# A change to a kernel

A Trainium2 kernel in raw Bass. Each change is traced through the code before it is run; then its result is given, and at the end why.

## The inputs

From the reference program:

~~~python
D_MODEL = 1024
BATCH = 1
SEQ = 256
DEPTH = 2
HEAD_DIM = 64
MIX_WIDTH = D_MODEL
N_HEADS_A = (MIX_WIDTH // 2) // (2 * HEAD_DIM)
DV_A = 2 * HEAD_DIM
N_HEADS_B = (MIX_WIDTH // 2) // HEAD_DIM
DILATED_PATTERNS = ((128, 1), (512, 4), (2048, 16))
N_HEADS_C = (MIX_WIDTH // 2) // HEAD_DIM
MOBA_BLOCK = 256
MOBA_TOPK = 3
MOBA_Q_CHUNK = 16
N_HEADS_D = (MIX_WIDTH // 2) // HEAD_DIM
FORGET_BIAS_INIT = 4.0
Q_BLOCK = 128
NUM_BUCKETS = 32
MAX_DISTANCE = 128
N_BIAS_HEADS = max(N_HEADS_A + N_HEADS_B, N_HEADS_C)
D_FF = -(-8 * D_MODEL // (3 * 256)) * 256
LN_EPS = 1e-5
DEEPNORM_ALPHA = (2 * DEPTH) ** 0.25
DEEPNORM_BETA = (8 * DEPTH) ** -0.25
ATTN_SCALE = HEAD_DIM ** -0.5
AB_SIZES = [N_HEADS_A * 2 * HEAD_DIM, N_HEADS_A * 2 * HEAD_DIM, N_HEADS_A * DV_A,
            N_HEADS_B * HEAD_DIM, N_HEADS_B * HEAD_DIM, N_HEADS_B * HEAD_DIM]
CD_SIZES = [N_HEADS_C * HEAD_DIM] * 3 + [N_HEADS_D * HEAD_DIM] * 3 + [N_HEADS_D]
IN_AB = sum(AB_SIZES)
NA_KH = 8
def setup_inputs(seed=0):
    out = dict(first_inputs(seed))
    for name, value in second_inputs(seed + 1).items():
        if name != "x":
            out[name + "_2"] = value
    return out
def setup_inputs(seed=0):
    import zlib
    import numpy as np
    out = dict(_drawn_inputs(seed))
    spreads = {}
    factors = {'b_ada': 3.955,
     'diff_subln_g': 8.0,
     'forget_b': 32.056,
     'b_ada_2': 2.797,
     'norm_g_2': 8.0,
     'qk_norm_g_2': 8.0,
     'na_rpb_2': 8.0,
     'wa_sink_2': 8.0}
    for name, (base, spread) in spreads.items():
        noise = np.random.default_rng([zlib.crc32(name.encode()), seed]).standard_normal(out[name].shape)
        drawn = base * np.exp(spread * noise) if base else spread * noise
        out[name] = jnp.asarray(drawn.astype(out[name].dtype))
    for name, factor in factors.items():
        out[name] = (out[name] * factor).astype(out[name].dtype)
    return out
~~~

## The kernel

This version passes the check below. Parts that the changes do not touch are left out, as marked.

~~~python
from contextlib import ExitStack
import numpy as np
import concourse.bass as bass
from concourse import mybir
F32 = mybir.dt.float32
F32R = mybir.dt.float32r
ALU = mybir.AluOpType
ACT = mybir.ActivationFunctionType
AX = mybir.AxisListType
P = 128
D = 1024
NT = D // P
T = 256
DFF = 2816
NF = DFF // P
DEPTH = 2
HD = 64
# ... lines 18 to 20 left out
SPLIT = 4
RAW = 4
ALPHA = (2 * DEPTH) ** 0.25
# ... lines 24 to 37 left out
def shape_constants():
# ... lines 39 to 42 left out
    half = np.arange(P) // HD
# ... lines 44 to 86 left out
class Tally:
    def __init__(self, sem, credit=0):
        self.sem, self.total, self.credit = sem, credit, credit
    def take(self, n):
        at = self.total
        self.total += n
        return at
# ... lines 94 to 104 left out
def each(eng, lo, hi, unroll, body, chain=None, links=0):
    for s in range(lo, hi):
        body(At(None, s, 1, 1))
class Chain:
    def __init__(self, eng, sem):
        self.eng, self.sem, self.k, self.reg, self.per = eng, sem, 0, None, 0
# ... lines 111 to 119 left out
    def wait(self, k):
        self.eng.wait_ge(self.sem, self.reg * self.per + k if self.reg is not None else k)
    def link(self, ins):
        self.wait(self.mark(ins))
class Chunk:
    def __init__(self, n, kind, weight, k0, kt, c0, cw, order):
        self.n, self.kind, self.weight = n, kind, weight
        self.k0, self.kt, self.c0, self.cw, self.order = k0, kt, c0, cw, order
        self.pieces = []
class Piece:
    def __init__(self, g, chunk, k0, kt):
        self.g, self.chunk, self.k0, self.kt = g, chunk, k0, kt
class Stage:
    def __init__(self, kind, *, ada=None, bias=None, bias_in=None, chunks=None, diff=None,
                 first=None, gain=None, gain_b=None, gate=None, groups=None, h_wait=None, half=None, hidden=None,
                 hi=None, host=None, items=None, koff=None, ktile=None, last_ln=None, layer=None, hosted=None,
# ... lines 136 to 142 stand in the diff
        self.hi, self.host, self.items, self.koff, self.ktile = hi, host, items, koff, ktile
        self.last_ln, self.layer, self.hosted, self.mm, self.n = last_ln, layer, hosted, mm, n
        self.name, self.nblk, self.need, self.normed, self.o_wait, self.out = name, nblk, need, normed, o_wait, out
        self.pairs, self.q_in, self.qoff, self.qtile, self.ready = pairs, q_in, qoff, qtile, ready
        self.rmm, self.ro, self.root, self.rows, self.sums, self.scale = rmm, ro, root, rows, sums, scale
# ... lines 148 to 154 stand in the diff
class Item:
    def __init__(self, what, chunk, grp, host, n):
        self.what, self.chunk, self.grp, self.host, self.n = what, chunk, grp, host, n
class Rows:
    def __init__(self, chunks, host, grp):
        self.chunks, self.host, self.grp = chunks, host, grp
class Half:
    def __init__(self, n, p, qt, nb, q, k, qoff, koff, vblk, vcol, vw, vrow, bias, sink, diff, out):
        self.n, self.p, self.qt, self.nb, self.q, self.k = n, p, qt, nb, q, k
        self.qoff, self.koff, self.vblk, self.vcol, self.vw, self.vrow = qoff, koff, vblk, vcol, vw, vrow
# ... lines 165 to 167 left out
class Step:
    def __init__(self, g, u, host, gg, ug, more=None):
        self.g, self.u, self.host, self.gg, self.ug, self.more = g, u, host, gg, ug, more
# ... lines 171 to 174 left out
def _build(nc, ctx, a, c, out):
    def sem(name):
        return ctx.enter_context(nc.semaphore(name))
    def sb(name, shape, dt=F32):
        return ctx.enter_context(nc.sbuf_tensor(name, shape, dt))
    X = sb("X", [P, NT, 2 * T])
# ... lines 181 to 185 left out
    T1 = sb("tmp1", [P, 2, 2 * T])
    T2 = sb("tmp2", [P, 2, 2 * T])
    RB = sb("rstd", [P, 2 * T])
    ident = sb("ident", [P, P])
    ones = sb("ones", [P, P])
    head_sum = sb("head_sum", [P, 32])
    rotate = sb("rotate", [P, P])
    SILU_C = sb("silu_c", [P, 24])
    C_COLS = sb("c_cols", [P, 24])
    B1 = sb("b_ada_cols", [P, 2, 48])
    B2 = sb("b_ada2_cols", [P, 2, 72])
    G_COLS = sb("gain_cols", [P, 112])
    E_COLS = sb("head_gain_cols", [P, 9])
    AD = [sb("ada0", [P, 48, 1]), sb("ada1", [P, 48, 1]), sb("ada2", [P, 72, 2]), sb("ada3", [P, 72, 2])]
    GS = sb("gain_scale", [P, NT, 2])
    ACC = sb("ada_partial", [P, 2, 2, AW])
    EPS = sb("eps", [P, 2])
    SINK = sb("sink", [P, 16])
    LAM = sb("lam", [P, 8])
    FB = sb("forget_bias", [8, 1])
    FH = sb("forget_hi", [P, KC, 8], F32R)
    FL = sb("forget_lo", [P, KC, 8], F32R)
    NSINK = sb("neg_sink", [P, 16])
    MX = sb("min_part", [P, 4])
    NM = sb("neg_max", [P, 4])
    ZERO = sb("zero_bias", [P, 1])
# ... lines 212 to 217 stand in the diff
        size = 4 * int(np.prod(shape[1:]))
        if at is None:
            at = used["at"]
            used["at"] = at + (size + 31) // 32 * 32
        return nc.alloc_sbuf_tensor_at(name, shape, dt, offset=at)
    AH = region("hidden_hi", [P, NF, 2 * T], F32R)
    AL = region("hidden_lo", [P, NF, 2 * T], F32R)
    used["at"] = base
# ... lines 226 to 231 left out
    o_at = used["at"]
# ... lines 233 to 239 left out
    assert used["at"] <= nc.sbuf_usable_end and base + 2 * NF * 2 * T * 4 <= nc.sbuf_usable_end
    used["at"] = base
    XIN = region("x_rows", [P, 2, D])
    ROWS = [region(f"rows{k}", [n, P]) for k, n in enumerate((120, 72, 72, 112, 9))]
# ... lines 244 to 256 left out
    SQUARES = [T1[:, 0, :], T1[:, 1, :], T2[:, 0, :], T2[:, 1, :]]
# ... lines 258 to 265 left out
    BANK = [ctx.enter_context(nc.psum_tensor(f"bank{b}", [P, 512], F32)) for b in range(8)]
    PAIR = [(BANK[0], BANK[1]), (BANK[2], BANK[3])]
    B_T, B_STAT, B_ADA = (BANK[4], BANK[5]), BANK[6], BANK[7]
# ... lines 269 to 275 left out
    piece_used = Tally(sem("piece_used"), SPLIT)
    ada_used, ada_sum, ada_out = sem("ada_used"), sem("ada_sum"), sem("ada_out")
    ev_act, ev_dve = Tally(sem("evac_act"), 2), Tally(sem("evac_dve"), 2)
    const_in, rows_in, setup_mm = sem("const_in"), sem("rows_in"), sem("setup_mm")
    tokens_in = sem("tokens_in")
    cond_in, ctx_in, ctx_mm, ctx_done = sem("cond_in"), sem("ctx_in"), sem("ctx_turned"), sem("ctx_done")
    TURN_BANKS = (3, 4, 5, 6)
    setup_act, t5_rows, region_free = sem("x_turned"), sem("t5_rows_ready"), sem("lambda_done")
    skew_out, skew_src, na_out = sem("skew_out"), sem("skew_src"), sem("na_out")
    silu_done, cols_done = sem("silu_done"), sem("cols_done")
    lam_sum, lam_exp = sem("lambda_sums"), sem("lambda_exp")
# ... lines 287 to 295 stand in the diff
    fg_x, fg_abs, fg_exp = sem("forget_logit"), sem("forget_abs"), sem("forget_exp")
    fg_cum, fg_sel = sem("forget_cum"), sem("forget_select")
    fg_in, fg_hi, fg_lo, fg_mm = sem("forget_in"), sem("forget_hi_done"), sem("forget_lo_done"), sem("forget_logits")
    qn_sq, qn_sums, qn_root = Tally(sem("qknorm_sq")), Tally(sem("qknorm_sums")), Tally(sem("qknorm_root"))
    qn_rstd, qn_mm, qn_read = Tally(sem("qknorm_rstd")), Tally(sem("qknorm_mm")), Tally(sem("qknorm_read"), 2)
    spread_in = sem("spread_in")
    scores, nmax = Tally(sem("scores")), Tally(sem("neg_max_ready"))
    exp_done, sink_done = Tally(sem("exp_done"), 4), Tally(sem("sink_exp_done"))
    scaled, probs = Tally(sem("row_scale_ready")), Tally(sem("probs_ready"))
    second = Tally(sem("second_map_scaled"))
    turned, copied = Tally(sem("probs_turned")), Tally(sem("turned_copied"), 2)
    pv_done, o_done = Tally(sem("pv_done")), Tally(sem("o_done"), 2)
# ... lines 308 to 310 left out
    credited = [piece_used, ev_act, ev_dve, h_ready, act32, stat_mm, act_ready,
                 exp_done, copied, o_done, qn_read]
    CHUNKS, PIECES, GROUPS, ADA = [], [], [], []
    W = {"ada": [a["w_ada"][0], a["w_ada"][1], a["w_ada_2"][0], a["w_ada_2"][1]]}
# ... lines 315 to 317 left out
    def chunk(kind, w, k0, kt, c0, cw=CW, order=None):
        ch = Chunk(len(CHUNKS), kind, w, k0, kt, c0, cw, order)
# ... lines 320 to 341 left out
        ch = chunk("a", view(W["ada"][m]), AK * (k % AG), AK, AW * (k // AG), AW, order=(m, k // AG))
# ... lines 343 to 361 left out
        return QB[:, t, :] if t < 8 else KB[:, t - 8, :]
    def place(t):
        r = [r for r in range(4) if t in ROUNDS[r]][0]
        return r, ROUNDS[r].index(t)
    def item_tiles(it):
        kind = it.what[0]
        return [12] if kind == "kv" else [(0 if kind == "q" else 8) + it.what[1] + j for j in range(2)] \
# ... lines 369 to 375 stand in the diff
        add("ada", chunks=[ada_chunk() for _ in range(n)], hosted=len(ADA))
    def need(ada, last):
        n = sum(ADA_CHUNKS[:ada]) + D // CW * (last + 1)
        assert n <= len(ADA), (n, len(ADA))
        return n // AG
    def mod(kind, ada, shift, scale, n, gain=None, gain_b=None, last_ln=False):
        s = add(kind, ada=ada, shift=shift, scale=scale, n=n, gain=gain, gain_b=gain_b, last_ln=last_ln,
                need=None if last_ln else need(ada, max(shift, scale)))
        if kind != "mod":
            s.x = x_ready.total
            s.stat_in, s.stat = stat_in.take(8), stat_mm.take(8)
            s.rstd = rstd_sq.take(1)
            if kind == "rms":
                s.quarters, s.spread, s.copied = rstd_in.take(1), rstd_mm.take(4), rstd_cp.take(2)
            if kind == "ln":
                s.mean, s.cen = mean_mm.take(1), centred.take(8)
        if kind == "ln":
            s.x_out = x_ready.take(1)
        if not last_ln:
            s.src = mod_src.take(8) if kind != "mod" else None
            s.hi, s.h = mod_hi.take(8), h_ready.take(8)
            s.xn = x_norm.take(8) if kind == "ln" else None
    def ffn(w_in, w_out, n, ada, gate, half, hosted, first, bare=(), twice=()):
        steps, host = [], hosted
        for s in range(NF // 2):
            g = chunk("g", view(w_in), 0, KC, CW * s)
            a1 = ada_chunk() if host and s not in bare and len(ADA) < sum(ADA_CHUNKS) else None
            u = chunk("g", view(w_in), 0, KC, DFF + CW * s)
            more = ada_chunk() if s in twice else None
            steps.append(Step(g=g, u=u, host=a1, gg=group("act"), ug=group("dve"), more=more))
        done = len(ADA) if steps[-1].host is None and host else None
        add("ffn_in", hosted=done, n=n, steps=steps, silu=silu_g.take(11), a32=act32.take(11), hi=act_hi.take(11),
            ready=act_ready.take(11), host=host)
        groups = []
        for m in range(4):
            cs = [chunk("g", view(w_out), k, min(KC, NF - k), CW * m) for k in range(0, NF, KC)]
            groups.append(Rows(chunks=cs, host=ada_chunk() if steps[-1].host and m < 3 else None,
# ... lines 413 to 426 stand in the diff
        for c0, what in items:
            if what[0] == "forget":
                st.items.append(Item(what=what, chunk=None, grp=None, host=None, n=n))
            else:
                ch = chunk("g", view(w), 0, KC, c0)
                host = ada_chunk() if len(st.items) < hosted else None
                st.items.append(Item(what=what, chunk=ch, grp=group("act"), host=host,
                                     n=q_n if what[0] == "q" else n))
        st.done = ev_act.total
        if layer >= 2:
            st.sq, st.sums, st.root, st.rstd = qn_sq.take(13), qn_sums.take(13), qn_root.take(4), qn_rstd.take(4)
            st.rows = {t: q_n if t < 8 else n for t in range(13)}
            st.mm, st.take = {}, {}
            for at in sorted(QK_AT):
                for what in QK_AT[at]:
                    if what[0] in ("spread", "rope", "dup"):
                        st.mm[what], st.take[what] = qn_mm.take(1), qn_read.take(1)
            st.bias_in = bias_in.total + 16 * 34
        st.hosted = len(ADA)
        state.update(q_in=st.done, normed=None, hosted=st.hosted)
    def heads(qtile, ktile, vcol, out, bias, sink=None, diff=False, nblk=lambda qt: 4, qoff=0, koff=0, vblk=0,
              vrow=640, vw=P):
        return [Half(n=0, p=p, qt=qt, nb=nblk(qt), q=qtile(p), k=ktile(p), qoff=qoff, koff=koff, vblk=vblk,
                     vcol=vcol(p), vw=vw, vrow=vrow, bias=bias and (lambda hh, p=p, qt=qt: bias(p, hh, qt)),
                     sink=None if sink is None else sink(p), diff=diff, out=out(p))
                for p in range(4) for qt in range(2)]
    def attention(halves, sub=None):
        s = add("attn", halves=halves, sub=sub, **state)
        s.bias_in = bias_in.total
# ... lines 456 to 472 left out
    def causal_heads(q, k, vcol, out_tile, bias, diff=False):
# ... lines 474 to 506 left out
    for l in range(DEPTH):
        last = l == DEPTH - 1
# ... lines 509 to 518 left out
        halves = heads(lambda p: p, lambda p: p, lambda p: P * p, lambda p: p,
# ... lines 520 to 522 left out
        if not last:
            one = dict(nblk=lambda qt: 2, qoff=T, koff=T, vblk=2, bias=None)
# ... lines 525 to 542 left out
        ch = p.chunk
# ... lines 544 to 548 left out
    def ahead(at, f, split, late):
        p = f(at.u)
        if p.g + SPLIT >= len(PIECES):
            return
        if PIECES[p.g + SPLIT].chunk.n - p.chunk.n > RAW:
            late.append(p.g + SPLIT)
        else:
            split(at, lambda s: PIECES[f(s).g + SPLIT])
    def wait_slot(eng, at, f):
        if f(at.u).n < RAW:
            return
        before = lambda s: CHUNKS[f(s).n - RAW]
        if before(at.u).kind == "g":
            wait_split(eng, at, lambda s: before(s).pieces[-2])
            if at.reg is not None:
                eng.sem_inc(sp_waited, 1)
            wait_split(eng, at, lambda s: before(s).pieces[-1])
        else:
            eng.wait_ge(ada_used, at(lambda s: before(s).raw_order + 1))
# ... lines 568 to 577 left out
    def _(sp):
# ... lines 579 to 597 left out
        def bias(s, part, parts):
# ... lines 599 to 611 left out
            else:
                tiles, row = [], NA_ROWS * NA_WIDTH
                for q in range(4):
                    half, qt = q % 2, q // 2
# ... lines 616 to 625 left out
            for dst, src in tiles[len(tiles) * part // parts:len(tiles) * (part + 1) // parts]:
                sp.dma_start(dst, src).then_inc(bias_in.sem, 16)
        for s, after in zip(PLAN, PLAN[1:] + [None]):
# ... lines 629 to 652 left out
    def _(pool):
        chain = Chain(pool, pool_chain)
# ... lines 655 to 681 left out
        def ffn_in(s):
            def step(at):
                t = at(lambda k: 2 * k)
                pool.wait_ge(act_hi.sem, at(lambda k: s.hi + k + 1))
                pool.tensor_tensor(AL[:, bass.ds(t, 2), 0:s.n], T2[:, :, 0:s.n],
                                   AH[:, bass.ds(t, 2), 0:s.n].bitcast(F32), ALU.subtract
                                   ).then_inc(act_ready.sem, 1)
# ... lines 689 to 712 left out
    def _(pe):
        closed, one = {"at": 0}, At(None, 0, 1, 1)
        def mm(o, w, x, start, stop):
            return pe.matmul(o, w, x, start=start, stop=stop, skip_group_check=True)
# ... lines 717 to 720 left out
        def ada(at, f):
            close(f(at.u).raw_order)
# ... lines 723 to 737 left out
        def wait_bank(at, f):
            g = f(at.u)
            if g.n >= 2:
                before = lambda s: GROUPS[f(s).n - 2]
                pe.wait_ge(before(at.u).tally.sem, at(lambda s: before(s).done))
        def features(at, f, grp, kt_all, k_base, xh, xl, n, width=2, left=None, ready=None, hook=None):
            ch = f(at.u)
            for i, pc in enumerate(ch.pieces):
                wait_split(pe, at, lambda s: f(s).pieces[i])
# ... lines 747 to 772 left out
        def modulated(last):
            return lambda kk: pe.wait_ge(h_ready.sem, last - NT + kk + 1)
        def qk_norm(s, i, j):
            for what in QK_AT.get((i, j), ()):
# ... lines 777 to 785 left out
                elif kind in ("spread", "rope", "dup"):
                    pe.wait_ge(qn_read.sem, s.take[what] - 1)
# ... lines 788 to 794 left out
                    elif kind == "rope":
                        pe.wait_ge(qn_read.sem, s.take["spread", t] + 1)
                        ins = mm(o[:, 0:T], rotate[:, :], qk_tile(t)[:, 0:T], True, True)
                    else:
                        pe.wait_ge(qn_read.sem, s.take["rope", 12] + 1)
                        ins = mm(o[:, :], dup[t][:, :], KB[:, 4, :], True, True)
                    ins.then_inc(qn_mm.sem, 1)
        def qkv(s):
            for i, it in enumerate(s.items):
                ch, grp = it.chunk, it.grp
                ready = modulated(s.ready) if it is s.items[0] else None
# ... lines 806 to 813 left out
                wait_bank(one, lambda _: grp)
                pair = PAIR[grp.n % 2]
# ... lines 816 to 841 left out
        def proj(s, norm):
            xh, xl, kt = (AH, AL, NF) if s.hidden else (HH, HL, NT)
            if not s.hidden:
                pe.wait_ge(o_done.sem, s.ready)
            def hidden(kk):
                if kk % 2 == 0:
                    pe.wait_ge(act_ready.sem, s.ready - NF // 2 + kk // 2 + 1)
            def two(at):
                for b in range(2):
                    grp = lambda k: s.groups[2 * k + b]
                    wait_bank(at, lambda k: grp(k).grp)
                    for j in range(len(grp(0).chunks)):
                        features(at, lambda k: grp(k).chunks[j], grp(at.u).grp, kt, KC * j, xh, xl, s.n,
                                 ready=hidden if s.hidden and at.u == 0 and b == 0 else None)
# ... lines 856 to 863 left out
        def setup():
# ... lines 865 to 874 left out
            mm(BANK[2][0:N_T5, 0:BIAS_L], TABLE[:, :], ONEHOT[:, :], True, True).then_inc(setup_mm, 1)
        def turn_tokens():
            pe.wait_ge(tokens_in, 16)
            for k, b in enumerate(TURN_BANKS):
# ... lines 879 to 883 left out
        def context():
            pe.wait_ge(ctx_in, 32)
            for f in range(NT):
                for q in range(2):
                    ins = pe.transpose(BANK[f // 2][:, T * (f % 2) + P * q:T * (f % 2) + P * q + P],
                                       X[:, 4 * q + f // 2, T + P * (f % 2):T + P * (f % 2) + P], ident[:, :])
            ins.then_inc(ctx_mm, 1)
        def sums(s, m, done=None):
            for t in (2 * m, 2 * m + 1):
# ... lines 893 to 898 stand in the diff
                elif s.kind == "rms":
                    squares(s, t, B_STAT)
        def squares(s, t, bank):
            pe.wait_ge(stat_in.sem, s.stat_in + t + 1)
# ... lines 903 to 913 stand in the diff
            for q in range(4):
                mm(BANK[q][:, 0:w], ones[32 * q:32 * q + 1, :], RB[32 * q:32 * q + 1, 0:w], True, True
                   ).then_inc(rstd_mm.sem, 1)
        def busy(n):
# ... lines 918 to 940 stand in the diff
                for _ in range(n if h.nb < 4 and h.vrow == D and not after_sub else 0):
                    mm(B_T[h.cp % 2][:, 0:P], ident[:, :], ones[:, :], True, True)
            def score(h):
                nk, at = P * h.nb, h.qoff + P * h.qt
                forget = h in FORGET
                if h is FORGET[0]:
# ... lines 947 to 950 left out
                for hh in range(2):
                    half = slice(HD * hh, HD * hh + HD)
                    ins = mm(o[hh][:, 0:nk], QB[half, h.q, at:at + P], KB[half, h.k, h.koff:h.koff + nk], True,
# ... lines 954 to 956 left out
                if forget:
                    sel = [NEGSEL[hh][:, 2 * h.p + hh, :] for hh in range(2)]
                    for hh in range(2):
                        mm(o[hh][:, 0:nk], sel[hh], NCUM[hh][:, 0:nk], False, False)
                    for b in range(h.nb):
                        for hh in range(2):
                            ins = mm(o[hh][:, P * b:P * b + P], CUM[hh][:, P * h.qt:P * h.qt + P], sel[hh], False,
# ... lines 964 to 966 left out
            def turn(h):
                for k in range(h.slots):
                    bank = B_T[h.cp % 2 if k == 0 else (h.cp + 1) % 2]
# ... lines 970 to 978 left out
            def values(h, pair):
                vb = VB[:, 0:4 * 640 if h.vrow == 640 else 2 * h.vrow].rearrange("p (b n) -> p b n", n=h.vrow)
                pe.wait_ge(copied.sem, h.cp + h.slots)
                if h.qt == 0:
                    pe.wait_ge(o_done.sem, h.o - 1)
# ... lines 984 to 992 left out
            def sub_sums():
                for j in range(2):
                    pe.wait_ge(sub_sq, j + 1)
                    pe.wait_ge(copied.sem, s.sub_cp + j - 1)
                    mm(B_T[(s.sub_cp + j) % 2][:, :], ones[:, :], T1[:, j, :], True, True).then_inc(sub_mm, 1)
# ... lines 998 to 1014 left out
        def finish(s):
            pe.wait_ge(x_ready.sem, s.x)
# ... lines 1017 to 1021 left out
        for before, s, after in zip([None] + PLAN, PLAN, PLAN[1:] + [None]):
# ... lines 1023 to 1043 left out
    def _(act):
        chain = Chain(act, act_chain)
        late = list(range(SPLIT))
        one = At(None, 0, 1, 1)
        def split(at, f):
# ... lines 1049 to 1058 left out
        def used(at, f):
            act.wait_ge(piece_used.sem, at(lambda s: f(s).g + SPLIT + 1))
        def rows(dst, src):
            act.dma_start(dst, src).then_inc(rows_in, 16)
        def setup():
# ... lines 1064 to 1085 left out
            for k, b in enumerate(TURN_BANKS):
                act.wait_ge(setup_mm, 4 + k)
                act.activation(X[:, 2 * k:2 * k + 2, 0:T], BANK[b][:, :].rearrange("p (t n) -> p t n", t=2),
                               ACT.Copy).then_inc(setup_act, 1)
        def lambdas():
            act.wait_ge(lam_sum, 1)
            act.activation(LAM[:, 2:4], LAM[:, 0:2], ACT.Exp).then_inc(lam_exp, 1)
            act.wait_ge(fg_in, 16)
            act.activation(FH[:, :, :], FRAW[:, :, :], ACT.Copy).then_inc(fg_hi, 1)
        def context():
            act.wait_ge(ctx_mm, 1)
            for b in range(4):
                act.activation(X[:, 2 * b:2 * b + 2, T:2 * T], BANK[b][:, :].rearrange("p (t n) -> p t n", t=2),
# ... lines 1099 to 1114 stand in the diff
            act.wait_ge(stat_mm.sem, s.stat + NT)
            bank, eps = (B_T[0], EPS[:, 0:1]) if s.kind == "ln" else (B_STAT, EPS[:, 1:2])
            w = s.n if s.kind == "ln" else s.n // 4
            act.activation(RB[:, 0:w], bank[:, 0:w], ACT.Sqrt, bias=eps, scale=1.0 / D).then_inc(rstd_sq.sem, 1)
            if s.kind == "rms":
                act.wait_ge(rstd_mm.sem, s.spread + 4)
                for q in (2, 3):
                    act.activation(RB[:, w * q:w * q + w], BANK[q][:, 0:w], ACT.Copy).then_inc(rstd_cp.sem, 1)
        def modulate(s):
            act.wait_ge(ada_out, s.need)
            ad = AD[s.ada]
            for t in range(NT):
                src = NORM_TILE[t % 4] if s.kind == "rms" else NORM_HALF[t % 4]
                if s.kind != "mod":
                    act.wait_ge(mod_src.sem, s.src + t + 1)
                for v in range(s.n // T):
                    cols, sh = slice(v * T, v * T + T), ad[:, 8 * s.shift + t, v:v + 1]
                    if s.kind == "rms":
                        ins = act.activation(HH[:, t, cols], src[:, cols], ACT.Identity, bias=sh)
                    elif s.kind == "ln":
                        ins = act.activation(HH[:, t, cols], src[:, cols], ACT.Identity, bias=GS[:, t, 1:2],
                                             scale=GS[:, t, 0:1])
                    else:
                        ins = act.activation(HH[:, t, cols], X[:, t, cols], ACT.Identity, bias=sh,
                                             scale=ad[:, 8 * s.scale + t, v:v + 1])
# ... lines 1140 to 1144 left out
            if s.kind == "ln":
                act.wait_ge(x_norm.sem, s.xn + NT)
        def qk_squares(s, it):
            pair = PAIR[it.grp.n % 2]
            for j, t in enumerate(item_tiles(it)):
# ... lines 1150 to 1152 left out
                act.activation(SQUARES[k][:, 0:w], pair[j][:, 0:w], ACT.Square).then_inc(qn_sq.sem, 1)
        def qk_roots(s, i, j):
            for kind, r in QK_AT.get((i, j), ()):
                if kind == "sums":
                    rows = slice(0, 32 * len(ROUNDS[r]))
                    act.wait_ge(qn_sums.sem, s.sums + ROUND_END[r])
                    if r:
                        act.wait_ge(qn_mm.sem, s.mm["spread", ROUNDS[r - 1][-1]] + 1)
                    act.activation(RB[rows, :], B_STAT[rows, :], ACT.Sqrt, bias=EPS[rows, 1:2], scale=1.0 / HD
                                   ).then_inc(qn_root.sem, 1)
        def qkv(s):
            if s.layer == 0:
                act.wait_ge(skew_out, 48)
            for i, it in enumerate(s.items):
                if it.what[0] == "forget":
                    forget_logs()
                    continue
                for j, p in enumerate(it.chunk.pieces):
# ... lines 1171 to 1176 stand in the diff
                    dst, t = (QB if kind == "q" else KB), it.what[1]
                    for j in range(2):
                        ins = act.activation(dst[:, t + j, 0:n], pair[j][:, 0:n], ACT.Copy,
                                             scale=-SCALE if s.first and kind == "q" else 1.0)
                elif kind == "v":
                    row = D if s.first else 640
                    v = VB[:, 0:n // P * row].rearrange("p (b n) -> p b n", n=row)
                    for j in range(n // T):
                        ins = act.activation(v[:, 2 * j:2 * j + 2, it.what[1]:it.what[1] + CW],
                                             pair[j][:, :].rearrange("p (b n) -> p b n", b=2), ACT.Copy)
                else:
                    v = VB[:, :].rearrange("p (b n) -> p b n", n=640)
                    act.activation(KB[:, 4, :], pair[0][:, :], ACT.Copy)
                    ins = act.activation(v[:, :, 512:640], pair[1][:, :].rearrange("p (b n) -> p b n", b=4),
                                         ACT.Copy)
                if s.layer >= 2:
                    qk_squares(s, it)
# ... lines 1194 to 1196 left out
        def ffn_in(s):
            n = s.n
            def hidden_hi(at):
                t = at(lambda k: 2 * k)
                wait_apart(act, act32.sem, at(lambda k: s.a32 + k + 1), act_waited)
                act.activation(AH[:, bass.ds(t, 2), 0:n], T2[:, :, 0:n], ACT.Copy).then_inc(act_hi.sem, 1)
            def step(at):
                gg = s.steps[at.u].gg
                for i in range(KC // PIECE):
                    ahead(at, lambda k: s.steps[k].g.pieces[i], split, late)
                used(at, lambda k: s.steps[k].g.pieces[-1])
                act.wait_ge(act32.sem, at(lambda k: s.a32 + k))
                act.activation(T1[:, 0, 0:n], PAIR[gg.n % 2][0][:, 0:n], ACT.Silu)
                act.activation(T1[:, 1, 0:n], PAIR[gg.n % 2][1][:, 0:n], ACT.Silu).then_inc(silu_g.sem, 1)
                act.wait_ge(silu_g.sem, at(lambda k: s.silu + k + 1))
                act.sem_inc(ev_act.sem, 1)
                for i in range(KC // PIECE):
                    ahead(at, lambda k: s.steps[k].u.pieces[i], split, late)
                hidden_hi(at)
            each(act, 0, 10, unroll(s), step)
# ... lines 1217 to 1222 stand in the diff
                    if m and ch is g.chunks[0]:
                        squares(norm, m - 1, s.groups[m - 1].grp.done)
        def forget_logs():
            act.wait_ge(fg_mm, 1)
            act.activation(FD, B_STAT[0:8, 0:T], ACT.Identity, bias=FB[:, 0:1]).then_inc(fg_x, 1)
            act.wait_ge(fg_abs, 1)
            chain.link(act.activation(FD_ABS, FD_ABS, ACT.Exp, scale=-1.0))
            act.activation(FD_ABS, FD_ABS, ACT.Ln, bias=1.0).then_inc(fg_exp, 1)
        def attn(s):
            hs = s.halves
            def exp(h):
                first = 2 * (h.n % 2)
                act.wait_ge(nmax.sem, h.mx + 1)
                if h.sink is not None:
                    act.wait_ge(nmax.sem, h.mx + 2)
                if h.n >= 2:
                    before = hs[h.n - 2]
                    act.wait_ge(turned.sem, before.tu + before.slots)
                for hh in range(2) if h.sink is not None else ():
                    act.activation(ES[:, first + hh:first + hh + 1], SINK[:, h.sink + hh:h.sink + hh + 1], ACT.Exp,
                                   bias=NM[:, first + hh:first + hh + 1]).then_inc(sink_done.sem, 1)
                for hh in range(2):
                    j, nk = first + hh, P * h.nb
                    act.wait_ge(nmax.sem, h.mx + hh + 1)
                    act.activation(PR[:, j, 0:nk], BANK[j][:, 0:nk], ACT.Exp, bias=NM[:, j:j + 1], scale=-1.0,
                                   accum_out=RS[:, j:j + 1]).then_inc(exp_done.sem, 1)
            def copy(h):
                for k in range(h.slots):
# ... lines 1251 to 1256 left out
                    bank = B_T[(h.cp + k) % 2]
                    act.activation(PT[:, slot % 4, 0:nb, :], bank[:, 0:P * nb].rearrange("p (b n) -> p b n", n=P),
                                   ACT.Copy).then_inc(copied.sem, 1)
            def sub_squares():
                for j in range(2):
                    act.wait_ge(o_done.sem, hs[4 * j + 3].o + 1)
# ... lines 1263 to 1281 left out
        for before, s, after in zip([None] + PLAN, PLAN, PLAN[1:] + [None]):
# ... lines 1283 to 1306 left out
    def _(dve):
        chain = Chain(dve, dve_chain)
        late = list(range(SPLIT))
        closed = {"read": 0, "acc": [0, 0]}
        one = At(None, 0, 1, 1)
        def split(at, f):
# ... lines 1313 to 1317 left out
        def used(at, f):
            dve.wait_ge(piece_used.sem, at(lambda s: f(s).g + SPLIT + 1))
        def ada(at, f, part=0, parts=1):
            ch = f(at.u)
            g, first = ch.raw_order // AG, ch.raw_order % AG * AK
            if part == 0:
                if first and g > closed["read"]:
                    close(ch.raw_order)
                wait_landed(dve, at, f)
                if first == 0 and g >= 2:
                    dve.wait_ge(ada_sum, g - 1)
            w, nv = raw_ap(ch.n, AK, AW), vectors(ch)
            for k in range(AK * part // parts, AK * (part + 1) // parts):
                for v in range(nv):
                    acc = ACC[:, g % 2, v, :]
                    i = first + k if ch.order[0] < 2 else 8 + 2 * (first + k) + v
                    if first + k == 0:
                        ins = dve.tensor_scalar(acc, w[:, k, :], SILU_C[:, i:i + 1], None, ALU.mult)
                    else:
                        chain.wait(closed["acc"][v])
                        ins = dve.scalar_tensor_tensor(out=acc, in0=w[:, k, :], scalar=SILU_C[:, i:i + 1], in1=acc,
                                                       op0=ALU.mult, op1=ALU.add)
                    closed["acc"][v] = chain.mark(ins)
            if part == parts - 1:
                chain.wait(closed["acc"][nv - 1])
                dve.sem_inc(ada_used, 1)
        def ahead_of(at, f, host=None, hook=None):
            n = len(f(at.u).pieces)
            for i in range(n):
                ahead(at, lambda k: f(k).pieces[i], split, late)
                if host:
                    ada(at, host, i, n)
                if hook:
                    hook(i)
# ... lines 1352 to 1378 left out
        def parameters():
# ... lines 1380 to 1395 left out
            dve.scalar_tensor_tensor(out=T5ROW[:, :], in0=BANK[2][0:N_T5, 0:BIAS_L], scalar=-1.0, in1=T5MASK[:, :],
                                     op0=ALU.mult, op1=ALU.add).then_inc(t5_rows, 1)
            dve.wait_ge(t5_rows, 1)
        def lambdas():
            pairs = LROW[:, :, :].rearrange("p (a b) d -> p a b d", b=2)
            chain.link(dve.tensor_tensor(LPROD[:, :, :], pairs[:, :, 0, :], pairs[:, :, 1, :], ALU.mult))
            dve.tensor_reduce(LAM[:, 0:2], LPROD[:, :, :], AX.X, ALU.add).then_inc(lam_sum, 1)
# ... lines 1403 to 1410 left out
        def norm(s):
            n, ad = s.n, AD[s.ada]
            rms = s.kind == "rms"
# ... lines 1414 to 1423 left out
            if s.kind == "ln":
                dve.wait_ge(mean_mm.sem, s.mean + 1)
                for t in range(NT):
                    dve.scalar_tensor_tensor(out=X[:, t, 0:n], in0=B_STAT[:, 0:n], scalar=-1.0 / D, in1=X[:, t, 0:n],
                                             op0=ALU.mult, op1=ALU.add).then_inc(centred.sem, 1)
                dve.wait_ge(centred.sem, s.cen + NT)
# ... lines 1430 to 1442 left out
            def scaled_tile(t):
                if rms:
                    if t >= 4:
                        dve.wait_ge(h_ready.sem, s.h + t - 3)
                    for v in range(n // T):
                        cols = slice(v * T, v * T + T)
# ... lines 1449 to 1465 left out
            def low_tile(t):
                if rms:
                    dve.wait_ge(mod_hi.sem, s.hi + t + 1)
                    for v in range(n // T):
                        cols = slice(v * T, v * T + T)
# ... lines 1471 to 1486 left out
            for t in range(NT + 1):
                if t < NT:
                    scaled_tile(t)
                if t and not s.last_ln:
                    low_tile(t - 1)
            if s.kind == "ln" and not s.last_ln:
                dve.wait_ge(x_norm.sem, s.xn + NT)
            if s.kind == "ln":
                dve.drain().then_inc(x_ready.sem, 1)
        def ffn_in(s):
            n = s.n
            def step(at):
                ahead_of(at, lambda k: s.steps[k].g, (lambda k: s.steps[k].host) if s.steps[at.u].host else None)
                ahead_of(at, lambda k: s.steps[k].u, (lambda k: s.steps[k].more) if s.steps[at.u].more else None)
                used(at, lambda k: s.steps[k].u.pieces[-1])
                dve.wait_ge(silu_g.sem, at(lambda k: s.silu + k + 1))
                dve.wait_ge(act_ready.sem, at(lambda k: s.ready + k))
                pair = PAIR[s.steps[at.u].ug.n % 2]
                for j in range(2):
                    ins = dve.tensor_tensor(T2[:, j, 0:n], T1[:, j, 0:n], pair[j][:, 0:n], ALU.mult)
                ins.then_inc(act32.sem, 1)
                dve.wait_ge(act32.sem, at(lambda k: s.a32 + k + 1))
                dve.sem_inc(ev_dve.sem, 1)
            each(dve, 0, 11, 2, step)
            if s.hosted:
                close(s.hosted)
        def proj(s):
# ... lines 1514 to 1544 stand in the diff
            dve.wait_ge(sub_rt, 1)
            for j in range(2):
                o, r = OF[:, 2 * j:2 * j + 2, :], T2[:, j, :].rearrange("p (t n) -> p t n", t=2)
                chain.link(dve.reciprocal(r, r))
                chain.link(dve.scalar_tensor_tensor(out=o, in0=o, scalar=E_COLS[:, 0:1], in1=r, op0=ALU.mult,
                                                    op1=ALU.mult))
                chain.link(dve.tensor_copy(HH[:, 2 * j:2 * j + 2, 0:T], o))
                chain.link(dve.tensor_tensor(HL[:, 2 * j:2 * j + 2, 0:T], o,
                                             HH[:, 2 * j:2 * j + 2, 0:T].bitcast(F32), ALU.subtract))
        def forget_cum():
            dve.wait_ge(fg_x, 1)
            dve.scalar_tensor_tensor(out=FD_ABS, in0=FD, scalar=-1.0, in1=FD, op0=ALU.mult, op1=ALU.max
# ... lines 1557 to 1560 left out
            chain.link(dve.drain())
            chain.link(dve.tensor_tensor(FD_MIN, FD_MIN, FD_ABS, ALU.subtract))
            dve.tensor_tensor_scan(CUM[0], FD_ONE.rearrange("p a b -> p (a b)"), FD_MIN, 0.0, ALU.mult, ALU.add
                                   ).then_inc(fg_cum, 1)
            dve.wait_ge(fg_cum, 1)
            dve.tensor_scalar(NCUM[0], CUM[0], -1.0, None, ALU.mult).then_inc(fg_cum, 1)
        def qk_norm(s, i, j):
            for what in QK_AT.get((i, j), ()):
                kind, t = what
# ... lines 1570 to 1573 left out
                elif kind == "neighbour":
                    dve.wait_ge(bias_in.sem, s.bias_in)
# ... lines 1576 to 1579 left out
                elif kind != "sums":
                    o = B_T[s.take[what] % 2]
                    dve.wait_ge(qn_mm.sem, s.mm[what] + 1)
# ... lines 1583 to 1595 left out
        def attn(s):
            dve.wait_ge(bias_in.sem, s.bias_in)
            hs = s.halves
            def maxima(h):
# ... lines 1600 to 1616 left out
                for hh in range(2) if h.bias else ():
                    j, w = first + hh, min(nk, T)
                    if free:
                        chain.wait(marks[hh])
# ... lines 1621 to 1642 left out
            def join(h):
                first, nk = 2 * (h.n % 2), P * h.nb
                dve.wait_ge(second.sem, h.second + 1)
                dve.scalar_tensor_tensor(out=PR[:, first, 0:nk], in0=PR[:, first, 0:nk], scalar=RI[:, first:first + 1],
                                         in1=PR[:, first + 1, 0:nk], op0=ALU.mult, op1=ALU.add).then_inc(probs.sem, 1)
            def take(h, pair):
                o = B_O[pair % 2][:, 0:T]
                dve.wait_ge(pv_done.sem, h.pv + 1)
                if h.diff:
                    dve.tensor_copy(OF[:, h.out, :], o).then_inc(o_done.sem, 1)
                else:
                    hi, lo = HH[:, h.out, h.qoff:h.qoff + T], HL[:, h.out, h.qoff:h.qoff + T]
                    chain.link(dve.tensor_copy(hi, o))
                    dve.tensor_tensor(lo, o, hi.bitcast(F32), ALU.subtract).then_inc(o_done.sem, 1)
# ... lines 1657 to 1725 left out
~~~

## The check

Each version is built for the chip and then run in the instruction-level simulator with its race detector on. The run must end, and the outputs must be finite and agree with the reference within bounds. A version can fail by a data race, a semaphore race, a deadlock, NaN or inf, wrong values, a read of memory that it has not written, or a refusal by the build. The simulator fills memory that was never written with NaN and refuses most reads of bytes that still belong to an earlier tile.

## Change 1, to the kernel above

~~~diff
--- before.py
+++ after.py
@@ -136,7 +136,8 @@
                  mm=None, n=None, name=None, nblk=None, need=None, normed=None, o_wait=None, out=None, pairs=None,
                  q_in=None, qoff=None, qtile=None, ready=None, rmm=None, ro=None, root=None, rows=None, sums=None, scale=None,
                  shift=None, silu=None, sink=None, sq=None, steps=None, take=None, unroll=None, vblk=None,
-                 vcol=None, vrow=None, vw=None, what=None, x=None, x_out=None, a32=None, halves=None, sub=None):
+                 vcol=None, vrow=None, vw=None, what=None, x=None, x_out=None, a32=None, halves=None, sub=None,
+                 tile6=None):
         self.kind, self.ada, self.bias, self.bias_in = kind, ada, bias, bias_in
         self.chunks, self.diff, self.first, self.gain, self.gain_b = chunks, diff, first, gain, gain_b
         self.gate, self.groups, self.h_wait, self.half, self.hidden = gate, groups, h_wait, half, hidden
@@ -148,7 +149,7 @@
         self.shift, self.silu, self.sink, self.sq, self.steps = shift, silu, sink, sq, steps
         self.take, self.unroll, self.vblk, self.vcol, self.vrow = take, unroll, vblk, vcol, vrow
         self.vw, self.what, self.x, self.x_out, self.a32 = vw, what, x, x_out, a32
-        self.halves, self.sub = halves, sub
+        self.halves, self.sub, self.tile6 = halves, sub, tile6
 class Group:
     def __init__(self, n, tally, done):
         self.n, self.tally, self.done = n, tally, done
@@ -212,6 +213,7 @@
     RS = sb("row_sum", [P, 4])
     ES = sb("sink_exp", [P, 4])
     RI = sb("row_scale", [P, 4])
+    ROOT1, EXP1 = sb("root_unread", [P, 1]), sb("exp_unread", [P, 1])
     base = (nc.sbuf_base + 63) // 64 * 64
     used = {"at": base}
     def region(name, shape, dt=F32, at=None):
@@ -287,9 +289,10 @@
     h_ready = Tally(sem("h_ready"), 2)
     mod_src, mod_hi, x_norm = Tally(sem("mod_src")), Tally(sem("mod_hi")), Tally(sem("x_normed"))
     centred = Tally(sem("centred"))
-    stat_in, stat_mm = Tally(sem("stat_in")), Tally(sem("stat_mm"), 2)
+    stat_in, stat_mm = Tally(sem("stat_in")), Tally(sem("stat_mm"), 4)
     rstd_in, rstd_mm, rstd_cp = Tally(sem("rstd_quarters")), Tally(sem("rstd_spread")), Tally(sem("rstd_copied"))
     rstd_sq, mean_mm, x_ready = Tally(sem("rstd_sqrt")), Tally(sem("mean_mm")), Tally(sem("x_ready"))
+    x_tile = Tally(sem("x_tile6"))
     silu_g, act32, act_hi = Tally(sem("silu_g")), Tally(sem("act32"), 1), Tally(sem("act_hi"))
     act_ready = Tally(sem("act_ready"), 1)
     bias_in = Tally(sem("bias_in"))
@@ -369,7 +372,7 @@
             if kind in "qk" else []
     def add(kind, **k):
         now = dict(h_wait=h_ready.total, o_wait=o_done.total, x=x_ready.total,
-                   bias_in=bias_in.total, last_ln=False)
+                   bias_in=bias_in.total, last_ln=False, tile6=x_tile.total)
         PLAN.append(Stage(kind, **{**now, **k}))
         return PLAN[-1]
     def ada_run(n):
@@ -413,14 +416,14 @@
                                grp=group("dve")))
         add("proj", hosted=len(ADA) if bare else None, n=n, groups=groups, ada=ada, gate=gate, half=half, hidden=True,
             first=first,
-            ready=act_ready.total, x_out=x_ready.take(1),
+            ready=act_ready.total, x_out=x_ready.take(1), tile6=x_tile.take(1),
             need=need(ada, gate))
     def w_out(w, n, ada, gate, first, hosted):
         groups = [Rows(chunks=[chunk("g", view(w), 0, KC, CW * m)], host=ada_chunk() if m < hosted else None,
                        grp=group("dve")) for m in range(4)]
         all_hosted = len(ADA) if ada in (0, 3) else None
         add("proj", hosted=all_hosted, n=n, groups=groups, ada=ada, gate=gate, half=False, hidden=False, first=first,
-            ready=o_done.total, x_out=x_ready.take(1),
+            ready=o_done.total, x_out=x_ready.take(1), tile6=x_tile.take(1),
             need=need(ada, gate))
     def qkv(w, items, n, hosted, q_n, layer):
         st = add("qkv", n=n, items=[], ready=h_ready.total, first=n == T, layer=layer)
@@ -893,6 +896,10 @@
                 if s.kind == "ln":
                     if done:
                         pe.wait_ge(ev_dve.sem, done)
+                    elif t == 6:
+                        pe.wait_ge(x_tile.sem, s.tile6)
+                    elif t == 7:
+                        pe.wait_ge(x_ready.sem, s.x)
                     ins = mm(B_STAT[:, 0:s.n], ones[:, :], X[:, t, 0:s.n], t == 0, t == NT - 1)
                     if t == NT - 1:
                         ins.then_inc(mean_mm.sem, 1)
@@ -903,11 +910,11 @@
             if s.kind == "rms":
                 w = s.n // 4
                 for q in range(4):
-                    ins = mm(bank[32 * q:32 * q + 32, 0:w], ones[:, 0:32], T1[:, t % 2, w * q:w * q + w], t == 0,
+                    ins = mm(bank[32 * q:32 * q + 32, 0:w], ones[:, 0:32], SQUARES[t % 4][:, w * q:w * q + w], t == 0,
                              t == NT - 1)
                 ins.then_inc(stat_mm.sem, 1)
             else:
-                mm(bank[:, 0:s.n], ones[:, :], T1[:, t % 2, 0:s.n], t == 0, t == NT - 1).then_inc(stat_mm.sem, 1)
+                mm(bank[:, 0:s.n], ones[:, :], SQUARES[t % 4][:, 0:s.n], t == 0, t == NT - 1).then_inc(stat_mm.sem, 1)
         def spread_rstd(s):
             pe.wait_ge(rstd_in.sem, s.quarters + 1)
             w = s.n // 4
@@ -918,23 +925,23 @@
             for _ in range(n):
                 mm(B_T[1][:, 0:P], ident[:, :], ones[:, :], True, True)
         def stats(s, before):
-            busy(6 if s.kind == "rms" else 4)
-            pe.wait_ge(x_ready.sem, s.x)
+            busy(4 if s.kind == "rms" else 3)
+            if before.kind != "proj":
+                pe.wait_ge(x_ready.sem, s.x)
             for m in range(3 if before.kind == "proj" else 0, 4):
                 sums(s, m)
             if s.kind == "ln":
                 busy(4)
                 for t in range(NT):
                     squares(s, t, B_T[0])
-                    busy(1)
             if s.last_ln:
                 context()
             if s.kind == "rms":
-                busy(10)
+                busy(6)
                 spread_rstd(s)
-                busy(18)
+                busy(13)
             else:
-                busy(20)
+                busy(14)
         def attn(s):
             def busy(h, n):
                 after_sub = s.sub and h.n in (s.sub[1] + 1, s.sub[1] + 2)
@@ -1099,16 +1106,20 @@
                                ACT.Copy).then_inc(ctx_done, 1)
             act.wait_ge(ctx_done, 4)
         def square(s, t):
-            act.wait_ge(stat_mm.sem, s.stat + t - 1)
-            act.activation(T1[:, t % 2, 0:s.n], X[:, t, 0:s.n], ACT.Square).then_inc(stat_in.sem, 1)
+            act.wait_ge(stat_mm.sem, s.stat + t - 3)
+            act.activation(SQUARES[t % 4][:, 0:s.n], X[:, t, 0:s.n], ACT.Square).then_inc(stat_in.sem, 1)
         def squares(s, m, done):
             if s.kind == "rms":
                 act.wait_ge(ev_dve.sem, done)
                 for t in (2 * m, 2 * m + 1):
                     square(s, t)
         def stats(s, before):
+            early = s.kind == "rms" and before.kind == "proj"
+            if early:
+                act.wait_ge(x_tile.sem, s.tile6)
+                square(s, 6)
             act.wait_ge(x_ready.sem, s.x)
-            for t in range(6 if s.kind == "rms" and before.kind == "proj" else 0, NT):
+            for t in range(7 if early else 0, NT):
                 if s.kind == "ln":
                     act.wait_ge(centred.sem, s.cen + t + 1)
                 square(s, t)
@@ -1171,6 +1182,8 @@
                     ahead(one, lambda _: p, split, late)
                     if s.layer >= 2:
                         qk_roots(s, i, j)
+                if it is s.items[-1]:
+                    act.activation(EXP1[:, :], ZERO[:, 0:1], ACT.Exp)
                 used(one, lambda _: it.chunk.pieces[-1])
                 pair, kind, n = PAIR[it.grp.n % 2], it.what[0], it.n
                 if kind in "qk":
@@ -1217,6 +1230,8 @@
             step(At(None, 10, 1, 1))
         def proj(s, norm):
             for m, g in enumerate(s.groups):
+                if m == 1:
+                    act.activation(ROOT1[:, :], EPS[:, 0:1], ACT.Sqrt)
                 for ch in g.chunks:
                     for p in ch.pieces:
                         ahead(one, lambda _: p, split, late)
@@ -1514,31 +1529,37 @@
             n, ad = s.n, AD[s.ada]
             dve.wait_ge(ada_out, s.need)
             for m, g in enumerate(s.groups):
+                last = g is s.groups[-1]
                 for ch in g.chunks:
-                    ahead_of(one, lambda _: ch, (lambda _: g.host) if g.host and ch is g.chunks[-1] else None)
-                used(one, lambda _: g.chunks[-1].pieces[-1])
-                pair = PAIR[g.grp.n % 2]
+                    if last and ch is g.chunks[-1]:
+                        n_ahead = len(ch.pieces) - 1
+                        for i, p in enumerate(ch.pieces[:-1]):
+                            ahead(one, lambda _: p, split, late)
+                            if g.host:
+                                ada(one, lambda _: g.host, i, n_ahead)
+                    else:
+                        ahead_of(one, lambda _: ch, (lambda _: g.host) if g.host and ch is g.chunks[-1] else None)
                 if m == 0 and s.half:
                     chain.link(dve.tensor_scalar(GS[:, :, 0:n // T], ad[:, 8 * s.gate:8 * s.gate + 8, 0:n // T], 0.5,
                                                  None, ALU.mult))
                 if s.first:
-                    for j in range(2):
-                        t = 2 * m + j
-                        ins = dve.tensor_scalar(T2[:, j, 0:n], pair[j][:, 0:n], ad[:, 8 * s.gate + t, :], None, ALU.mult)
-                    chain.link(ins)
-                    ins = dve.scalar_tensor_tensor(out=X[:, 2 * m:2 * m + 2, 0:n], in0=X[:, 2 * m:2 * m + 2, 0:n],
-                                                   scalar=ALPHA, in1=T2[:, :, 0:n], op0=ALU.mult, op1=ALU.add)
-                else:
-                    for j in range(2):
-                        t = 2 * m + j
-                        for v in range(n // T):
-                            cols = slice(v * T, v * T + T)
-                            gate = GS[:, t, v:v + 1] if s.half else ad[:, 8 * s.gate + t, v:v + 1]
-                            ins = dve.scalar_tensor_tensor(out=X[:, t, cols], in0=pair[j][:, cols], scalar=gate,
-                                                           in1=X[:, t, cols], op0=ALU.mult, op1=ALU.add)
+                    x = X[:, 2 * m:2 * m + 2, 0:n]
+                    chain.link(dve.tensor_scalar(x, x, ALPHA, None, ALU.mult))
+                used(one, lambda _: g.chunks[-1].pieces[-1])
+                pair = PAIR[g.grp.n % 2]
+                for j in range(2):
+                    t = 2 * m + j
+                    for v in range(n // T):
+                        cols = slice(v * T, v * T + T)
+                        gate = GS[:, t, v:v + 1] if s.half else ad[:, 8 * s.gate + t, v:v + 1]
+                        ins = dve.scalar_tensor_tensor(out=X[:, t, cols], in0=pair[j][:, cols], scalar=gate,
+                                                       in1=X[:, t, cols], op0=ALU.mult, op1=ALU.add)
+                    if last and j == 0:
+                        ins.then_inc(x_tile.sem, 1)
                 chain.link(ins)
                 dve.sem_inc(g.grp.tally.sem, 1)
             dve.sem_inc(x_ready.sem, 1)
+            ahead(one, lambda _: s.groups[-1].chunks[-1].pieces[-1], split, late)
             if s.hosted:
                 close(s.hosted)
         def sub_norm():
~~~

### Trace

1. Hunks in order.
- `Stage` gains `tile6`.
- `ROOT1, EXP1`: two [P,1] F32 SBUF tensors.
- `stat_mm` credit goes from 2 to 4; new semaphore and tally `x_tile`.
- `add` defaults `tile6=x_tile.total`; both `proj` adds take one.
- PE `sums`: new waits at t=6 and t=7 for ln.
- PE `squares` reads `SQUARES[t % 4]` (T1 and T2) instead of T1.
- PE `stats`: `busy` counts change, and the `x_ready` wait is skipped after a proj.
- ACT `square` writes `SQUARES[t % 4]` and waits `t - 3`; ACT `stats` squares tile 6 early.
- ACT dummy Exp in `qkv`, dummy Sqrt in `proj`.
- DVE `proj`: the last `ahead` moves after `x_ready`; for `first`, X is scaled by ALPHA before `used`, and T2 is no longer scratch; `x_tile` is incremented after tile 6.

2. Tally numbers. `add("proj", ..., tile6=x_tile.take(1))` evaluates the take first, so the k-th proj stores k-1 and the total becomes k. The following norm is added through `add` without `tile6`, so it gets k. DVE runs `ins.then_inc(x_tile.sem, 1)` once per proj, in the last group at j=0, on the last v. That is tile 2*3+0 = 6. The k-th increment therefore satisfies `wait_ge(x_tile.sem, k)`, with one incrementing engine. `x_tile` has no credit and needs none.

3. Is the four-slot ring guarded? `s.stat` starts at 4 on the first norm, and `stat_mm` is in `credited`. Reusing slot t%4 needs matmul t-4 finished: count 4+(t-4)+1 = t+1 = s.stat+t-3. The code waits exactly that. At t=0 the wait is 1, met by credit; t=3 waits 4, also credit; t=4 waits 5, one real matmul; t=7 waits 8, four matmuls. For the second norm s.stat=12, and t=0 waits 9, meaning matmul 4 of the norm before. The final `s.stat + NT` still means all eight. In the rms branch four matmuls share one increment on the last; TensorE matmuls complete in program order, as the Trainium skill's TensorE page states.

4. T2 is newly written by `square`; who else may still hold it? After `ffn_in`, Pool reads `T2[:, :, 0:s.n]` and increments `act_ready`. PE's `hidden` waits `act_ready` up to `s.ready` during the first chunks of group 0 (kk=0,2,...,20 give 11 waits). DVE then passes `used`, increments the group tally, and ACT's `squares` waits `ev_dve.sem, done` before writing. That chain orders Pool's read first. ACT's own read in `hidden_hi` is covered by the same chain, since Pool waits on its `act_hi` increment before its own read.

5. DVE in `proj` used T2 as scratch for `first` in the old code. For `first` the new body writes only X, so this use of T2 is gone. `sub_norm` uses T2 through `chain.link` and precedes proj on DVE; ACT's square waits a later DVE increment.

6. After squares, the next writer of T2 is DVE: the norm's scaled tile in an rms, its low tile in an ln other than the last. The rstd comes from ACT's Sqrt, which waits all eight `stat_mm`. The exact DVE waits are in the left-out lines around 1430-1442, but the value dependency needs the rstd. In an ln followed by rms, DVE drains before `x_ready`, and ACT waits `x_ready` before its squares.

7. `x_ready` removed from PE after a proj: what did it also protect? For rms, `squares` waits `stat_in`, and ACT waited `x_tile` for tile 6 or `x_ready` for tile 7. `spread_rstd` writes BANK[0..3], two of which DVE's last group was reading. It waits `rstd_in` first; that follows ACT's Sqrt, which follows ACT's `x_ready` wait, which follows DVE's `chain.link(ins)`. So the bank reuse stays ordered. For ln, t=6 waits `x_tile`, t=7 waits `x_ready`; the mean goes into B_STAT, and squares into B_T[0] wait `stat_in`, behind `centred`. `busy` writes B_T[1], and it already preceded the old wait.

8. Tile 6 read early against DVE's tile 7 write: the columns differ (X[:,6,:] against X[:,7,:]). With n=512, two instructions write tile 6 and only the v=1 one increments. VectorE's queue is strict FIFO in the Trainium skill, and an engine update fires on instruction completion, so v=0 has finished too. ACT's `square(s, 6)` waits stat_mm s.stat+3, matmul 2; PE's sums for tiles 0-5 precede `stats`, since `stats` starts at m=3 after a proj. The next loop starts at `7 if early`, so squares number 6+1+1 = 8, matching `stat_in.take(8)`.

9. X scaled before `used`: who may still read X[:, 2m:2m+2, 0:n]? After attention DVE has waited `pv_done`, which lies after qkv's use of HH and so after ACT's `modulate` read X. After `ffn_in` DVE has waited `silu_g`, behind `modulate` on ACT. The mean sums running meanwhile on PE touch tiles below 2m only, and `context` works on columns T:2T. `chain.link` waits before the in-place add, so the read-after-write on DVE is closed. Values: ALPHA·X + pair·gate, as before. `first` goes with n=T, so v is 0 only and `ad[..., 0:1]` lies within AD's last size 1. The old branch ignored `half`; whether a stage has both is set in left-out calls, and nothing printed shows it.

10. GS is now written before `used` for `half`; its readers, among them DVE's rms scaled tiles and ACT's ln modulate of an earlier stage, are behind `silu_g`. Closed.

11. The moved `ahead`. The last piece g was itself split by the `ahead` of piece g-4, earlier. `used` waits on g, so no cycle arises. The delayed call splits g+4, needed by PE features after this stage's pieces and by SP's `wait_slot`; ACT and PE stats wait `x_tile` and `x_ready`, both incremented before it. Does `n_ahead` reach zero? `wait_slot` indexes `pieces[-2]`, so weight chunks have at least two pieces. `ada` parts run 0..n_ahead-1 and the last satisfies `part == parts - 1`, so `ada_used` is still incremented.

12. Dummy activations: EXP1 and ROOT1 have no readers and are written by ACT alone. Inputs `ZERO[:, 0:1]` and `EPS[:, 0:1]` are [P,1] SBUF, legal for ScalarE. EPS is already a Sqrt bias; ZERO's writer is in left-out setup lines. Any table switch is loaded ahead by the build. Space grows by tens of bytes; the total cannot be formed.

13. Weighing: no printed line leaves a reader or writer unordered, counts agree with the four credits, and no wait precedes its own increment. The riskiest new access is ACT's square into T2, closed by `act.wait_ge(stat_mm.sem, s.stat + t - 3)` together with the `ev_dve` wait. Residual doubt lies in ZERO's writer and unseen users of T2. The forecast is a pass.

Verdict before the run: it passes the check (chance of passing: 82 in 100).

### Result

The version passed the check. It also gave the right result on a Trainium2 chip.

## Why change 1 passed

A near version deadlocked:

~~~text
DeadlockException: Deadlock detected!
simulate(): machine quiescent with 21 timeline(s) still parked — deadlock:
  core 0 I-1251: parked on SemWait { wait: SyncWait { sync_type: semaphore, id: 147, ant_name: Some("act_hi"), wait_mode: sem_ge_imm, wait_value: Some(1), wait_reg: None }, receive_overhead_ns: 35 }
  core 0 I-185: parked on SemWait { wait: SyncWait { sync_type: semaphore, id: 108, ant_name: Some("ada_used"), wait_mode: sem_ge_imm, wait_value: Some(20), wait_reg: None }, receive_overhead_ns: 0 }
[cut]
~~~

From that version to this one:

~~~diff
--- before.py
+++ after.py
@@ -1533,6 +1533,9 @@
                 for ch in g.chunks:
                     if last and ch is g.chunks[-1]:
-                        for p in ch.pieces[:-1]:
+                        n_ahead = len(ch.pieces) - 1
+                        for i, p in enumerate(ch.pieces[:-1]):
                             ahead(one, lambda _: p, split, late)
+                            if g.host:
+                                ada(one, lambda _: g.host, i, n_ahead)
                     else:
                         ahead_of(one, lambda _: ch, (lambda _: g.host) if g.host and ch is g.chunks[-1] else None)
~~~

The easiest place to break is the special case for the last group in DVE's `proj`. It replaces `ahead_of`, which both splits pieces ahead and runs the hosted ada chunk through `ada(at, host, i, n)`. In the printed code only `ada`, at `if part == parts - 1`, executes `dve.sem_inc(ada_used, 1)`.

In this version the loop over `ch.pieces[:-1]` calls `ada(one, lambda _: g.host, i, n_ahead)` with `n_ahead = len(ch.pieces) - 1`. The parts run from 0 to n_ahead - 1, the bounds `AK * part // parts` cover all of AK, and the last part increments `ada_used`.

The near version kept `ahead` and dropped the `ada` call, so a chunk hosted by a last group was never consumed. `wait_slot` guards the reuse of an ada chunk's raw slot with a wait on `ada_used` for `raw_order + 1`. The message shows I-185 parked on `ada_used` at 20, likely this wait. I-1251 parked on `act_hi` at 1 is likely Pool's first `ffn_in` wait, starved behind it.

`w_out` gives a host wherever `m < hosted`, so m = 3 has one if hosted is 4; those calls are left out. The rule comes from the code: every hosted chunk needs its one `ada_used` increment. The message confirms it.

The trace in hindsight. The forecast was right. Step 11 decided it: it saw that "the last satisfies `part == parts - 1`, so `ada_used` is still incremented", which is what the near version lost with its `ada` call, though it did not ask which last groups carry a host.

Step 6 leaned on left-out waits around the rstd, step 9 on left-out calls for `half` with `first`, and step 12 on left-out setup for ZERO. The pass settles those doubts for the simulator, and the correct chip run supports them there.

To carry over. When a special-case loop replaces a helper that also carries hosted work, check that every side effect of the helper, here the part count that ends in `ada_used`, still happens once per hosted chunk.
